# A change to a kernel

A Trainium2 kernel in raw Bass. Each change is traced through the code before it is run; then its result is given, and at the end why.

## The inputs

From the reference program:

~~~python
D_MODEL = 1024
BATCH = 1
SEQ = 2048
DEPTH = 1
CHUNK = 64
SB_BLOCK = 128
PLE_DIM = 256
MIX_WIDTH = D_MODEL
SB_WIDTH = MIX_WIDTH // 2
ML_WIDTH = MIX_WIDTH - SB_WIDTH
SB_HEADS = 8
SB_HEAD_DIM = SB_WIDTH // SB_HEADS
ML_HEADS = 4
ML_HEAD_DIM = ML_WIDTH // ML_HEADS
CONV_K = 4
EPS = 1e-6
SPLIT_SIZES = (SB_WIDTH, SB_WIDTH, SB_WIDTH, SB_WIDTH, ML_WIDTH, ML_WIDTH, ML_WIDTH, ML_WIDTH, ML_WIDTH, ML_HEADS, ML_HEADS)
N_IN = 4 * SB_WIDTH + 5 * ML_WIDTH + 2 * ML_HEADS
kernel_name = 'hybrid_stickbreaking_mlstm_block'
_drawn_inputs = setup_inputs
def setup_inputs(seed: int = 0) -> dict:
    key = jax.random.key(seed)
    ks = jax.random.split(key, 15)
    nrm = jax.random.normal
    f32 = jnp.float32
    return {
        'x': nrm(ks[0], (BATCH, SEQ, D_MODEL), f32),
        'p': nrm(ks[1], (DEPTH, BATCH, SEQ, PLE_DIM), f32),
        'pre_norm_w': 1.0 + 0.05 * nrm(ks[2], (DEPTH, D_MODEL), f32),
        'w_in': nrm(ks[3], (DEPTH, D_MODEL, N_IN), f32) * D_MODEL ** -0.5,
        'ml_conv_w': nrm(ks[4], (DEPTH, CONV_K, 2 * ML_WIDTH), f32) * CONV_K ** -0.5,
        'ml_conv_b': 0.02 * nrm(ks[5], (DEPTH, 2 * ML_WIDTH), f32),
        'ml_i_bias': 0.1 * nrm(ks[6], (DEPTH, ML_HEADS), f32),
        'ml_f_bias': jnp.linspace(3.0, 6.0, ML_HEADS, dtype=f32)[None, :] + 0.01 * nrm(ks[7], (DEPTH, ML_HEADS), f32),
        'sb_norm_w': 1.0 + 0.05 * nrm(ks[8], (DEPTH, SB_WIDTH), f32),
        'ml_norm_w': 1.0 + 0.05 * nrm(ks[9], (DEPTH, ML_WIDTH), f32),
        'w_out': nrm(ks[10], (DEPTH, MIX_WIDTH, D_MODEL), f32) * MIX_WIDTH ** -0.5,
        'post_norm_w': 1.0 + 0.05 * nrm(ks[11], (DEPTH, D_MODEL), f32),
        'ple_w_up': nrm(ks[12], (DEPTH, PLE_DIM, D_MODEL), f32) * PLE_DIM ** -0.5,
        'ple_w_gate': nrm(ks[13], (DEPTH, D_MODEL, D_MODEL), f32) * D_MODEL ** -0.5,
        'ple_b_gate': 0.02 * nrm(ks[14], (DEPTH, D_MODEL), f32),
    }
def setup_inputs(seed=0):
    import zlib
    import numpy as np
    out = dict(_drawn_inputs(seed))
    spreads = {}
    factors = {'ml_conv_b': 5.754, 'ml_i_bias': 64.0, 'ple_b_gate': 22.889}
    for name, (base, spread) in spreads.items():
        noise = np.random.default_rng([zlib.crc32(name.encode()), seed]).standard_normal(out[name].shape)
        drawn = base * np.exp(spread * noise) if base else spread * noise
        out[name] = __import__('jax').numpy.asarray(drawn.astype(out[name].dtype))
    for name, factor in factors.items():
        out[name] = (out[name] * factor).astype(out[name].dtype)
    return out
~~~

## The kernel

This version passes the check below. Parts that the changes do not touch are left out, as marked.

~~~python
from contextlib import ExitStack
import concourse.bass as bass
import concourse.mybir as mybir
P = 128
F32 = mybir.dt.float32
F32R = mybir.dt.float32r
BF16 = mybir.dt.bfloat16
ALU = mybir.AluOpType
ACT = mybir.ActivationFunctionType
AX = mybir.AxisListType
SEQ, D_MODEL, PLE = 2048, 1024, 256
SB_WIDTH, ML_WIDTH = 512, 512
SB_HEADS, SB_DIM = 8, 64
ML_HEADS, ML_DIM = 4, 128
CONV_K = 4
EPS = 1e-6
SB_SCALE = SB_DIM ** -0.5
ML_SCALE = ML_DIM ** -0.5
TOK = SEQ // P
KT = D_MODEL // P
GROUP = 512
TG = SEQ // GROUP
BANKS = 4
GATES = 2 * ML_HEADS
GATE_COL = 4 * SB_WIDTH + 5 * ML_WIDTH
EARLY = (2, 0, 1, 4, 5)
LATE = (6, 3, 8, 7)
GROUPS = len(EARLY)
MASKED = -1e30
BIG = 2.0 ** 100
LN_MAX = 40.0
def until(engine, semaphore, count):
# ... lines 33 to 39 stand in the diff
        sems = []
        def sem(name):
            sems.append(ctx.enter_context(nc.semaphore(name)))
            return sems[-1]
        ident = sb("a_ident", [P, P])
        cw = sb("conv_w", [P, 2 * TG, CONV_K])
        cb = sb("conv_b", [P, 2 * TG])
        pre_w = sb("pre_w", [P, D_MODEL])
        minus_half = sb("a_minus_half", [P, 1])
        eps = sb("a_eps", [P, 1])
        x_in = [sb(f"x_in{i}", [P, D_MODEL]) for i in range(2)]
        xn = [sb(f"xn{i}", [P, D_MODEL]) for i in range(2)]
        mean_sq = sb("a_mean_sq", [P, 2])
        mean_eps = sb("a_mean_eps", [P, 2])
        rstd = sb("a_rstd", [P, 2])
        uT_hi = sb("uT_hi", [P, KT, SEQ], F32R)
        uT_lo = sb("uT_lo", [P, KT, SEQ], F32R)
        wg_raw = sb("wg_raw", [P, KT, GATES])
        wg_pair = sb("wg_pair", [P, KT, 2 * GATES], F32R)
        wg_hi = sb("wg_hi", [P, KT, 2 * GATES], F32R)
# ... lines 60 to 65 left out
        pt = [ctx.enter_context(nc.psum_tensor(f"a_pt{i}", [P, GROUP], F32)) for i in range(2)]
        po = [ctx.enter_context(nc.psum_tensor(f"a_po{i}", [P, GROUP], F32)) for i in range(BANKS)]
# ... lines 68 to 88 left out
        evacuated = [sem(f"evacuated{i}") for i in range(BANKS)]
# ... lines 90 to 131 left out
        block = ctx.enter_context(nc.Block())
        @block.gpsimd
        def _(pool):
# ... lines 135 to 137 left out
            nc.gpsimd.memset(wg_hi[:, :, GATES:].bitcast(F32), 0.0).then_inc(wg_zeroed, 1)
# ... lines 139 to 141 left out
            for n in range(4):
                ks = slice(n * KT // 4, (n + 1) * KT // 4)
                pool.dma_start(w_raw[:, ks, :], w_view[:, ks, EARLY[0] * GROUP:(EARLY[0] + 1) * GROUP]).then_inc(first_w_loaded[n], 16)
            with nc.allow_non_contiguous_dma("eight gate columns"):
                pool.dma_start(wg_raw[:], w_view[:, :, GATE_COL:GATE_COL + GATES]).then_inc(wg_loaded, 16)
# ... lines 147 to 154 left out
            for g, columns in enumerate(EARLY[1:] + LATE[:1]):
                pool.wait_ge(w_lo_done, (g + 1) * KT)
                pool.dma_start(w_raw[:], w_view[:, :, columns * GROUP:(columns + 1) * GROUP]).then_inc(w_loaded, 16)
        @block.sync
        def _(sp):
# ... lines 160 to 163 left out
            def store_qk(n, t, rows, cols):
                i = t % 2
                sp.wait_ge(staged_hi[i], 2 * n + (t // 2 + 1))
                sp.dma_start(qk_hi[rows, cols], stage_hi[i][:, 0:GROUP].bitcast(F32)).then_inc(stored_hi[i], 16)
                sp.wait_ge(evacuated[t], n + 2)
                sp.dma_start(qk_lo[rows, cols], stage_lo[i][:].bitcast(F32)).then_inc(stored_lo[i], 16)
            def store_v(m, t):
# ... lines 171 to 173 left out
                sp.dma_start(v_pair[:, rows, 0, :].rearrange("h p d -> p h d"),
                             stage_hi[i][:, 0:GROUP].bitcast(F32).rearrange("p (h d) -> p h d", h=SB_HEADS))\
                    .then_inc(stored_hi[i], 16)
                sp.wait_ge(evacuated[t], n + 2)
                sp.dma_start(v_pair[:, rows, 1, :].rearrange("h p d -> p h d"),
# ... lines 179 to 185 left out
            sp.dma_start(pre_w[:], pre_norm_w.broadcast_to([P, D_MODEL])).then_inc(consts_loaded, 16)
# ... lines 187 to 190 left out
                for j in range(CONV_K):
                    sp.dma_start(cw[:, :, j], conv_w[j, :].rearrange("(c p) -> p c", p=P)).then_inc(conv_w_loaded, 16)
                sp.dma_start(cb[:], conv_b.rearrange("a (c p) -> p (a c)", p=P)).then_inc(conv_w_loaded, 16)
            def store_u(tile):
                for part, uT in enumerate((uT_hi, uT_lo)):
                    sp.dma_start(u_pair[tile, :, part, :, :], uT[:, :, tile * P:(tile + 1) * P].bitcast(F32))\
                        .then_inc(u_stored, 16)
            for m in range(2 * TG):
                for t in range(TG):
                    store_qk(m + TG, t, slice(m * P, (m + 1) * P), slice(t * GROUP, (t + 1) * GROUP))
                    if t % 2:
                        store_u(2 * m + t // 2)
            for m in range(2 * TG):
# ... lines 204 to 218 stand in the diff
                i = j % 2
                act.wait_ge(x_loaded[i], 32 * q + (16 * (j // 2) + 16))
                act.wait_ge(u_lo_done, 8 * q + (2 * j + 2))
                nc.scalar.activation(xn[i][:], x_in[i][:], ACT.Square, scale=D_MODEL ** -0.5,
                                     accum_out=mean_sq[:, i:i + 1]).then_inc(mean_sq_done, 1)
            def high(q, j):
                for h in range(2):
                    act.wait_ge(xpose_done, 8 * q + (2 * j + h + 1))
                    nc.scalar.copy(uT_hi[:, 4 * h:4 * h + 4, bass.ds((4 * q + j) * P, P)],
                                   pt[h][:].rearrange("p (k t) -> p k t", k=4)).then_inc(u_hi_done, 1)
            def split(g, ks=range(KT)):
                if g > 0:
                    act.wait_ge(w_loaded, 16 * g)
                for k in ks:
# ... lines 233 to 238 left out
                    nc.scalar.copy(w_hi[:, k, :], w_raw[:, k, :]).then_inc(w_hi_done, 1)
            def evacuate_hi(g, scale):
                def tile(m, t):
                    act.wait_ge(out_ready, 4 * m + (16 * g + t + 2))
                    act.wait_ge(stored_hi[t % 2], 32 * m + 16 * (2 * TG * g + t // 2 + 1))
                    act.wait_ge(evacuated[(t + 2) % BANKS], m + (TG * g + (1 if t < 2 else 2)))
                    nc.scalar.mul(stage_hi[t % 2][:, 0:GROUP], po[t][:], scale).then_inc(staged_hi[t % 2], 1)
                return tile
            def evacuate_conv(g):
# ... lines 248 to 251 left out
                def tile(m, t):
                    act.wait_ge(out_ready, 4 * m + (16 * g + t + 2))
                    act.wait_ge(halo_done, TG * m + (TG * TG * (g - 3) + t + 1))
                    nc.scalar.copy(conv_in[t % 2][:, HALO:], po[t][:]).then_inc(evacuated[t], 1)
# ... lines 256 to 274 left out
            for g, evacuate in ((1, evacuate_hi(1, -SB_SCALE)),
                                (2, evacuate_hi(2, 1.0)), (3, evacuate_conv(3)), (4, evacuate_conv(4))):
                if g == 2:
                    act.wait_ge(wg_loaded, 16)
                    nc.scalar.copy(wg_pair[:, :, 0:GATES], wg_raw[:]).then_inc(wg_hi_done, 1)
                    nc.scalar.copy(wg_hi[:, :, 0:GATES], wg_raw[:]).then_inc(wg_hi_done, 1)
                whole_group(act.Fori, evacuate, lambda ks: split(g + 1, ks))
            for t in (1, 3):
                act.wait_ge(out_ready, 16 * GROUPS + (t + 2))
                act.wait_ge(w_lo_done, (GROUPS + 1) * KT)
                nc.scalar.copy(w_raw[0:2 * GATES, t, :], po[t][0:2 * GATES, :]).then_inc(evacuated[t], 1)
        @block.vector
        def _(dve):
            for s, count in ([(x_read, 1), (x_read, 1), (u_lo_done, 4), (w_used, KT - 1), (out_ready, 1),
                              (tap_done, 2 * CONV_K)] +
                             [(s, 1) for s in evacuated + staged] +
# ... lines 291 to 305 left out
            def split(g, ks=range(KT)):
                for k in ks:
                    dve.wait_ge(w_hi_done, KT * g + (k + 1))
                    nc.vector.tensor_tensor(w_lo[:, k, :], w_raw[:, k, :], w_hi[:, k, :].bitcast(F32),
                                            ALU.subtract).then_inc(w_lo_done, 1)
            def evacuate_lo(g, factor):
                def tile(m, t):
                    dve.wait_ge(staged_hi[t % 2], 2 * m + (2 * TG * g + t // 2 + 1))
                    dve.wait_ge(stored_lo[t % 2], 32 * m + 16 * (2 * TG * g + t // 2 + 1))
                    nc.vector.scalar_tensor_tensor(out=stage_lo[t % 2][:], in0=po[t][:], scalar=factor,
                                                   in1=stage_hi[t % 2][:, 0:GROUP].bitcast(F32), op0=ALU.mult,
                                                   op1=ALU.subtract).then_inc(evacuated[t], 1)
                return tile
            def convolve(g):
                def tile(m, t):
# ... lines 321 to 327 left out
                    dve.wait_ge(evacuated[t], m + (TG * g + 2))
# ... lines 329 to 354 left out
            for g, evacuate in ((1, evacuate_lo(1, -SB_SCALE)),
                                (2, evacuate_lo(2, 1.0)), (3, convolve(3)), (4, convolve(4))):
                if g == 2:
                    dve.wait_ge(wg_hi_done, 1)
                    nc.vector.tensor_tensor(wg_pair[:, :, GATES:], wg_raw[:], wg_pair[:, :, 0:GATES].bitcast(F32),
# ... lines 360 to 366 left out
            for t in (0, 2):
                dve.wait_ge(out_ready, 16 * GROUPS + (t + 2))
                dve.wait_ge(w_lo_done, (GROUPS + 1) * KT)
                nc.vector.tensor_copy(w_raw[0:2 * GATES, t, :], po[t][0:2 * GATES, :]).then_inc(evacuated[t], 1)
        @block.tensor
        def _(pe):
            PARTS = ((1, 0), (0, 1), (0, 0))
# ... lines 374 to 382 left out
            def first_tile(q, j):
                pe.wait_ge(evacuated[j], q + 1)
                pe.wait_ge(u_lo_done, 8 * q + (2 * j + 2 + 4))
                final = 4 * q + j == TOK - 1
                for k in range(KT):
                    pe.wait_ge(w_lo_done, k + 1)
                    for n, (w_part, u_part) in enumerate(PARTS):
# ... lines 390 to 402 left out
            def group(g):
                for m in range(TG):
                    for t in range(BANKS):
                        pe.wait_ge(evacuated[t], TG * g + (m + 1))
                        first, final = (m, t) == (0, 0), (m, t) == (TG - 1, BANKS - 1)
                        for k in range(KT):
                            if first:
                                pe.wait_ge(w_lo_done, KT * g + (k + 1))
                            for n, (w_part, u_part) in enumerate(PARTS):
# ... lines 412 to 416 left out
                                mm.then_inc(w_used, 1)
                        mm.then_inc(out_ready, 1)
            with pe.Fori(1, GROUPS) as g:
                group(g)
            pe.wait_ge(wg_lo_done, 1)
            pe.wait_ge(wg_hi_done, 2)
            pe.wait_ge(wg_zeroed, 1)
            for t in range(TG):
                pe.wait_ge(evacuated[t], TG * GROUPS + 1)
                for k in range(KT):
                    for n, (w, u) in enumerate(((wg_hi, uT_lo), (wg_pair, uT_hi))):
                        mm = pe.matmul(po[t][0:2 * GATES, :], w[:, k, :], u[:, k, t * GROUP:(t + 1) * GROUP],
                                       start=(k == 0 and n == 0), stop=(k == KT - 1 and n == 1))
                mm.then_inc(out_ready, 1)
# ... lines 431 to 437 stand in the diff
        def sem(name):
            return ctx.enter_context(nc.semaphore(name))
        def psum(name, shape):
            return ctx.enter_context(nc.psum_tensor(name, shape, F32))
        BUFS, YS, PARTS, QS, US = 12, 4, 3, 3, 3
        units, jobs, groups, starts, ends, heads = [], [], [], [], [], []
        for head in range(SB_HEADS):
            heads.append(len(units))
            for group in range(TG):
                starts.append(len(units))
                for c in reversed(range(group + 1)):
                    for r in range(4):
                        keys = (r + 1) * P if c == group else GROUP
                        units.append((head, len(groups), r, c * GROUP, keys, c == group, c == 0))
                        r0 = r if c == group else 0
                        jobs.append((head, 4 * c + r, r0 * P, c == group and r == 0, c == 0 and r == 3))
                ends.append(len(units) - 1)
                groups.append((head, group))
        UNITS = len(units)
        heads.append(UNITS)
# ... lines 458 to 462 left out
        H_LAG, V_LAG, R_LAG, W_LAG, O_LAG, Y_LAG = 10, 12, 13, 14, 15, 16
# ... lines 464 to 491 left out
        kst = [kst_or_w, sb("kst1", [P, SEQ], F32R)]
        qst_hi = [sb(f"qst_hi{s}", [P, GROUP], F32R) for s in range(QS)]
        qst_lo = [sb(f"qst_lo{s}", [P, GROUP], F32R) for s in range(QS)]
        v = [v_or_qk, sb("b_v1", [P, TOK, 2 * SB_DIM], F32R)]
        buf = [sb(f"b_buf{s}", [P, GROUP]) for s in range(BUFS)]
        carry = sb("b_carry", [P, 8])
        aT = [sb(f"b_aT{s}", [P, GROUP]) for s in range(2)]
        a_hi = [sb(f"b_a_hi{s}", [P, GROUP], F32R) for s in range(PARTS)]
        a_lo = [sb(f"b_a_lo{s}", [P, GROUP], F32R) for s in range(PARTS)]
        o_sb = [sb(f"b_o_sb{s}", [P, GROUP]) for s in range(2)]
        y_out = [sb(f"b_y_out{s}", [P, 4, SB_DIM]) for s in range(2)]
        u_in = [t.rearrange("p (a k t) -> p a k t", a=2, k=KT) for t in spare]
        p_out = [sb(f"b_p_out{s}", [P, GROUP]) for s in range(2)]
        ident = sb("b_ident", [P, P])
        ident_b = sb("b_ident_b", [P, P], BF16)
        future = sb("b_future", [P, P], BF16)
        zeroed = sem("b_zeroed")
        consts_ready = sem("b_consts_ready")
# ... lines 510 to 516 stand in the diff
        ln_done = sem("ln_done")
        ends_masked = sem("ends_masked")
        future_hidden = sem("future_hidden")
        sp_done = sem("sp_done")
        seed_done = sem("seed_done")
        log_done = sem("log_done")
        carried = sem("carried")
        turned_done = sem("turned_done")
        aT_done = sem("aT_done")
        hi_done = sem("a_hi_done")
        lo_done = sem("a_lo_done")
        av_done = sem("av_done")
        o_copied = sem("o_copied")
        o_turned = sem("o_turned")
        o_read = sem("o_read")
        y_stored = [sem(f"y_stored{s}") for s in range(2)]
        u_loaded = [sem(f"b_u_loaded{s}") for s in range(US)]
# ... lines 534 to 543 left out
        raw = w_raw[:].rearrange("p k n -> p (k n)").rearrange("p (k n) -> p k n", n=D_MODEL)
        w_out_raw = [raw[:, k % 4, :] for k in range(KT)]
        def load_q(sp, n):
            head, group = groups[n]
            rows, cols, s = (slice(head * SB_DIM, (head + 1) * SB_DIM), slice(group * GROUP, (group + 1) * GROUP),
                             n % QS)
            for tile, part in ((qst_hi, qk_hi), (qst_lo, qk_lo)):
                sp.dma_start(tile[s][0:SB_DIM, :].bitcast(F32), part[rows, cols]).then_inc(q_loaded[s], 16)
                sp.dma_start(tile[s][SB_DIM:, :].bitcast(F32), part[rows, cols]).then_inc(q_loaded[s], 16)
        def load_k(sp, head, cols, loaded):
            rows = slice(SB_WIDTH + head * SB_DIM, SB_WIDTH + (head + 1) * SB_DIM)
            sp.dma_start(kst[head % 2][0:SB_DIM, cols].bitcast(F32), qk_hi[rows, cols]).then_inc(loaded, 16)
            sp.dma_start(kst[head % 2][SB_DIM:, cols].bitcast(F32), qk_lo[rows, cols]).then_inc(loaded, 16)
        def load_v(sp, head, tiles, loaded):
            rows = v_pair[head:head + 1, tiles.start * P:tiles.stop * P, :, :]
            sp.dma_start(v[head % 2][:, tiles, :].bitcast(F32), rows.rearrange("a (j p) b d -> p (a j) (b d)", p=P))\
                .then_inc(loaded, 16)
        def load_u(sp, f):
            sp.dma_start(u_in[f % US][:].bitcast(F32), u_pair[f % TOK]).then_inc(u_loaded[f % US], 16)
        H = ML_HEADS
        R = H * TOK
        g = GateRows(nc, ctx)
# ... lines 566 to 571 left out
        block = ctx.enter_context(nc.Block())
        @block.gpsimd
        def _(pool):
            for s in ended:
# ... lines 576 to 591 left out
            def split(m):
                cols = slice(jobs[m][2], GROUP)
# ... lines 594 to 599 left out
            def mlstm_constants():
# ... lines 601 to 609 left out
                for part in range(M_PARTS):
                    if part:
                        pool.wait_ge(g.sel_ready, part)
                    nc.gpsimd.affine_select(out=ml.sel[:], in_=ml.sel[:], compare_op=ALU.not_equal, fill=1.0,
                                            base=-part * H, pattern=[[-1, H], [0, P]], channel_multiplier=1)\
# ... lines 615 to 627 left out
        def _(sp):
            def store_y(n):
                head, group = groups[n]
                sp.wait_ge(o_read, n + 1)
                sp.dma_start(y_rows[group * GROUP:(group + 1) * GROUP, head * SB_DIM:(head + 1) * SB_DIM]
# ... lines 633 to 637 left out
            def load_late_w(n):
                until(sp, late_w_lo_done, KT * (n - 1))
                cols = slice(LATE[n] * GROUP, (LATE[n] + 1) * GROUP)
                sp.dma_start(w_raw[:], w_view[:, :, cols]).then_inc(late_w_loaded, 16)
            def load_mlstm(c):
                sp.wait_ge(late_stored[0], 16 * ((len(LATE) - 1) * TOK // 2 + 1))
                sp.wait_ge(late_stored[1], 16 * ((len(LATE) - 1) * TOK // 2 + 1))
                rows = slice(c * P, (c + 1) * P)
# ... lines 646 to 650 left out
            def step(n):
                if n in late_start:
                    f = late_start.index(n)
                    if f > 0 and f + US - 1 < TILES:
                        sp.wait_ge(late_done, f)
                        load_u(sp, f + US - 1)
# ... lines 657 to 661 left out
                if n - 1 in heads[1:] and heads.index(n - 1) + 1 < SB_HEADS:
                    sp.wait_ge(y_done, n - 1)
                    load_k(sp, heads.index(n - 1) + 1, slice(0, SEQ), k_loaded[(heads.index(n - 1) + 1) % 2])
                if n - V_LAG - 1 in heads[1:] and heads.index(n - V_LAG - 1) + 1 < SB_HEADS:
                    head = heads.index(n - V_LAG - 1) + 1
                    sp.wait_ge(av_done, n - V_LAG - 1)
                    load_v(sp, head, slice(0, TOK), v_loaded[head % 2])
# ... lines 669 to 680 left out
                if n == heads[SB_HEADS - 1] + V_LAG + 2:
                    sp.wait_ge(av_done, heads[SB_HEADS - 1])
                    for c in range(2):
                        sp.dma_start(ml.qk[c], ml_t[:, c * P:(c + 1) * P].rearrange("(j p) t -> p j t", p=P))\
                            .then_inc(ml.qk_loaded[c], 16)
                for k in range(4, KT):
                    if n == LATE_STEPS + (k - 4) // 2 + 1:
                        sp.wait_ge(w_out_lo_done, k - 3)
                        load_w_out(k)
            def load_gates():
                sp.wait_ge(gates_stored, 16 * TG)
                rows = gates_t.rearrange("(g h) (c t) -> g (h c) t", g=4, t=P)
                sp.dma_start(g.f_row[:], rows[1]).then_inc(g.f_loaded, 16)
                sp.dma_start(g.carry_row[:], rows[3]).then_inc(g.f_loaded, 16)
                sp.dma_start(g.floor_row[:], rows[2]).then_inc(g.i_loaded, 16)
                with nc.allow_non_contiguous_dma("eight biases"):
                    for h in range(H):
                        sp.dma_start(g.bias[h * TOK:(h + 1) * TOK, 1:2], ml_f_bias[0:1, h:h + 1].broadcast_to([TOK, 1]))\
                            .then_inc(g.f_loaded, 16)
                    sp.dma_start(g.i_row[:], rows[0]).then_inc(g.i_loaded, 16)
# ... lines 701 to 711 stand in the diff
                    load_q(sp, 2)
                    load_gates()
                if n == 12:
                    load_k(sp, 1, slice(0, SEQ), k_loaded[1])
                if n == 16:
                    load_v(sp, 1, slice(0, TOK), v_loaded[1])
                if n == GATE_PE[2]:
                    sp.wait_ge(g.parts, 5)
                    sp.dma_start(neg_m_rows.rearrange("a r t -> r a t"), ml.neg_m_parts[:]).then_inc(ml.neg_m_stored, 16)
                    other_loads(sp)
                step(n)
            for s in range(2):
                sp.wait_ge(y_stored[s], 16 * len(groups) // 2)
                sp.wait_ge(late_stored[s], 16 * TILES // 2)
        @block.tensor
        def _(pe):
# ... lines 728 to 732 left out
                    else:
                        pe.wait_ge(aT_done if kind == "job" else o_read, n + 1)
            def turn(m):
                tile = m // 4 * 4
                r0, key, slot = jobs[m][2] // P, m % 4 * P, slot_of_job[m]
                pe.wait_ge(log_done, tile + 4)
                free_turned(slot)
                for r in range(r0, 4):
                    mm = pe.transpose(turned[slot % 2][:, r * P:(r + 1) * P], buf[(tile + r) % BUFS][:, key:key + P],
                                      ident[:])
                mm.then_inc(turned_done, 1)
            def score(u):
                head, group, r, key0, keys, first, last = units[u]
# ... lines 746 to 754 stand in the diff
                q = slice(r * P, (r + 1) * P)
                out, k = y[u % YS][:, 0:keys], kst[head % 2][:, key0:key0 + keys]
                pe.matmul(out, qst_lo[group % QS][:, q], k, start=True, stop=False)
                pe.matmul(out, qst_hi[group % QS][:, q], k, start=False, stop=True).then_inc(y_done, 1)
            def hide_future(u):
                keys, first = units[u][4:6]
                if first:
                    pe.wait_ge(e_done, u + 1)
                    pe.matmul(y[u % YS][:, keys - P:keys], ident_b[:], future[:], start=False, stop=True,
                              skip_group_check=True).then_inc(future_hidden, 1)
            def times_v(m):
                head, block_of_keys, col, first, last = jobs[m]
                if m == 0:
                    pe.wait_ge(v_start_loaded, 16)
                if m == starts[1] or m in heads[1:]:
                    pe.wait_ge(v_loaded[head % 2], 16 * (head // 2) + 16)
                if first:
                    until(pe, o_copied, passed(ends, m))
                pe.wait_ge(lo_done, m + 1)
                pair = v[head % 2][:, block_of_keys, :]
                pe.matmul(o[:, col:], pair, a_lo[m % PARTS][:, col:], start=first, stop=False)
                pe.matmul(o[:, col:], pair, a_hi[m % PARTS][:, col:], start=False, stop=last).then_inc(av_done, 1)
            def turn_o(m):
                if m in ends:
                    k = ends.index(m)
                    slot = slot_of_out[k]
                    pe.wait_ge(o_copied, k + 1)
                    free_turned(slot)
                    for r in range(4):
                        mm = pe.transpose(turned[slot % 2][:, r * P:(r + 1) * P], o_sb[k % 2][:, r * P:(r + 1) * P],
                                          ident[:])
                    mm.then_inc(o_turned, 1)
# ... lines 787 to 794 stand in the diff
                    if n > 0 and t == 0 and part == 0:
                        pe.wait_ge(late_w_lo_done, KT * (n - 1) + k + 1)
                    u_part, w = ((0, w_lo), (1, w_hi), (0, w_hi))[part]
                    mm = pe.matmul(late[:], u_in[f % US][:, u_part, k, :], w[:, k, :], start=(i == 0),
                                   stop=(i == PASSES - 1))
                    if t == TOK - 1 and part == 2 and k < KT - 1:
                        mm.then_inc(late_w_used, 1)
                    if i == PASSES - 1:
                        mm.then_inc(late_done, 1)
            def gates_turned(i):
                slot = slot_of_gate[i]
                bank = turned[slot % 2]
                free_turned(slot)
                if i == 0:
# ... lines 809 to 816 left out
                else:
                    pe.wait_ge(g.act, 6)
                    for n, t in enumerate((g.a_row, g.carry_row, g.floor_row, g.key_row)):
# ... lines 820 to 841 left out
        def _(act):
# ... lines 843 to 847 left out
            def weights(m):
                cols = slice(jobs[m][2], GROUP)
# ... lines 850 to 853 left out
            def log_one_plus_exp(u):
                keys, first = units[u][4:6]
                cols = slice(0, keys - 1 if first else keys)
# ... lines 857 to 872 left out
            def split_w(n):
                for late_n in range(1, len(LATE)):
                    for k in range(KT):
                        if n == split_step(late_n, k) + 1:
# ... lines 877 to 881 left out
                            nc.scalar.copy(w_hi[:, k, :], w_raw[:, k, :]).then_inc(late_w_hi_done, 1)
# ... lines 883 to 888 left out
            def gates_exp(n):
                if n == 21:
                    act.wait_ge(g.dve, 1)
                    nc.scalar.activation(g.sp_row[:], g.f_row[:], ACT.Exp).then_inc(g.act, 1)
                if n == 22:
                    act.wait_ge(g.act, 1)
                    nc.scalar.activation(g.sp_row[:], g.sp_row[:], ACT.Ln, bias=1.0).then_inc(g.act, 1)
                if n == 37:
                    act.wait_ge(g.dve, 11)
                    nc.scalar.activation(g.chunk_decay[:], g.chunk_decay[:], ACT.Exp).then_inc(g.act, 1)
                if n == 40:
                    act.wait_ge(g.dve, 12)
                    nc.scalar.activation(g.key_row[:], g.a_row[:], ACT.Exp, bias=g.m_col[:, 1:2]).then_inc(g.act, 1)
                if n == 41:
                    act.wait_ge(g.dve, 14)
                    nc.scalar.activation(g.carry_row[:], g.m_row[:], ACT.Exp, bias=g.m_col[:, 0:1], scale=-1.0)\
                        .then_inc(g.act, 1)
# ... lines 906 to 913 stand in the diff
                    carry_over(n - C_LAG)
                if has(n - R_LAG):
                    copy_o(n - R_LAG)
                if has(n - X_LAG):
                    weights(n - X_LAG)
                if has(n - E_LAG):
                    log_one_plus_exp(n - E_LAG)
                if n + 1 in late_start[1:]:
                    read_late(late_start.index(n + 1) - 1)
                split_w(n)
                gates_exp(n)
                for k in range(KT):
                    if n == LATE_STEPS + k // 2:
                        split_w_out(k)
        @block.vector
        def _(dve):
# ... lines 930 to 940 left out
            def softplus(u):
                keys, first = units[u][4:6]
                cols = slice(0, keys - 1 if first else keys)
# ... lines 944 to 964 left out
            def gates(n):
# ... lines 966 to 1022 left out
                if n in (41, 42, 43):
                    part = n - 41
                    if part:
                        dve.wait_ge(g.parts, 2 * part)
                    else:
                        dve.wait_ge(g.dve, 13)
                    nc.vector.tensor_copy(ml.neg_m_parts[:, part, :], ml.neg_m_row[:]).then_inc(g.parts, 1)
                    if part < M_PARTS - 1:
                        dve.wait_ge(g.parts, 2 * part + 1)
                        nc.vector.tensor_tensor(ml.neg_m_row[:], ml.neg_m_row[:], ml.neg_m_parts[:, part, :],
# ... lines 1033 to 1042 left out
            def split_w(n):
                for late_n in range(1, len(LATE)):
                    for k in range(KT):
                        if n == split_step(late_n, k) + 2:
                            dve.wait_ge(late_w_hi_done, KT * (late_n - 1) + k + 1)
                            nc.vector.tensor_tensor(w_lo[:, k, :], w_raw[:, k, :], w_hi[:, k, :].bitcast(F32),
# ... lines 1049 to 1068 left out
def split_weights(nc, tiles, raw, hi, lo, loaded, hi_done, lo_done):
    N = len(raw)
    every = range(len(tiles))
    def load(sp, ks=every):
        for k in ks:
            until(sp, lo_done, k - N + 1)
            sp.dma_start(raw[k % N][:, 0:D_MODEL], tiles[k]).then_inc(loaded[k % N], 16)
    def high(act, ks=every):
        for k in ks:
            act.wait_ge(loaded[k % N], 16 * (k // N + 1))
            nc.scalar.copy(hi[k], raw[k % N][:, 0:D_MODEL]).then_inc(hi_done, 1)
    def low(dve, ks=every):
        for k in ks:
            dve.wait_ge(hi_done, k + 1)
            nc.vector.tensor_tensor(lo[k], raw[k % N][:, 0:D_MODEL], hi[k].bitcast(F32), ALU.subtract)\
# ... lines 1084 to 1087 left out
M_PARTS = 3
class MlstmBuffers:
    def __init__(self, nc, ctx, qk_slots):
        def sb(name, shape, dt=F32):
            return ctx.enter_context(nc.sbuf_tensor(name, shape, dt))
# ... lines 1093 to 1101 left out
        self.neg_m = sb("c_neg_m", [M_PARTS * H, SEQ], BF16)
        self.neg_m_stored = ctx.enter_context(nc.semaphore("neg_m_stored"))
        self.neg_m_loaded = ctx.enter_context(nc.semaphore("neg_m_loaded"))
# ... lines 1105 to 1111 left out
        self.norm_w_loaded = ctx.enter_context(nc.semaphore("c_norm_w_loaded"))
        self.qk_loaded, self.v_loaded, self.gates_loaded = (
            [ctx.enter_context(nc.semaphore(f"{name}{s}")) for s in range(2)]
            for name in ("c_qk_loaded", "c_v_loaded", "c_gates_loaded"))
class GateRows:
    def __init__(self, nc, ctx):
        def row(name, shape):
            return ctx.enter_context(nc.sbuf_tensor(name, shape, F32))
        def sem(name):
            return ctx.enter_context(nc.semaphore(name))
# ... lines 1122 to 1150 left out
def mlstm_and_output_projection(nc, ml, x, w_hi, w_lo, post_norm_w, ml_t, proj_n, y_rows,
                                residual, ring, ring_loaded, ring_tiles, h_stored):
    with ExitStack() as ctx:
        def sb(name, shape, dt=F32):
            return ctx.enter_context(nc.sbuf_tensor(name, shape, dt))
        def sem(name):
            return ctx.enter_context(nc.semaphore(name))
        def psum(name, shape):
            return ctx.enter_context(nc.psum_tensor(name, shape, F32))
# ... lines 1160 to 1164 left out
        post_w = sb("c_post_w", [P, D_MODEL])
# ... lines 1166 to 1173 left out
        y_in = [sb(f"c_y_in{s}", [P, SB_WIDTH]) for s in range(2)]
        x_in = [sb(f"c_x{s}", [P, D_MODEL]) for s in range(2)]
        h_out = [sb(f"c_h{s}", [P, D_MODEL]) for s in range(2)]
# ... lines 1177 to 1181 left out
        y = [sb(f"c_y{s}", [P, D_MODEL]) for s in range(2)]
        squares = sb("c_squares", [P, D_MODEL])
# ... lines 1184 to 1225 left out
        block = ctx.enter_context(nc.Block())
# ... lines 1227 to 1238 left out
        def tile(c):
            return bass.ds(c * P, P) if not isinstance(c, int) else slice(c * P, (c + 1) * P)
        def at(c):
            return bass.ds(c, 1) if not isinstance(c, int) else slice(c, c + 1)
# ... lines 1243 to 1245 left out
        def _(sp):
            def step(c, s):
                if has(c, 0) and not (isinstance(c, int) and c < 2):
                    until(sp, update_done, 2 * c - 2)
                    src = ml_t[:, tile(c)].rearrange("(j p) t -> p j t", p=P)
# ... lines 1251 to 1259 left out
                if isinstance(c, int) and c == 1:
                    sp.dma_start(post_w[:], post_norm_w.broadcast_to([P, D_MODEL])).then_inc(post_w_loaded, 16)
# ... lines 1262 to 1273 left out
            def prefetch(slots):
                for n in slots:
                    sp.dma_start(ring[n][:, 0:D_MODEL], ring_tiles[n]).then_inc(ring_loaded[n], 16)
# ... lines 1277 to 1282 left out
        def _(pe):
# ... lines 1284 to 1331 left out
            def project(d, s, n):
                until(pe, yT_lo_done, 2 * d + 2)
                until(pe, out_read, 2 * d - 1 + n)
                for k in range(KT):
                    for j, (yT, w) in enumerate(((yT_lo, w_hi), (yT_hi, w_lo), (yT_hi, w_hi))):
# ... lines 1337 to 1358 left out
        def _(act):
# ... lines 1360 to 1392 left out
            def square(b, s):
                act.wait_ge(y_loaded[s], loads(b, s, 16))
                until(act, ss_done, 2 * b)
                nc.scalar.activation(squares[:, 0:SB_WIDTH], y_in[s][:],
                                     ACT.Square, scale=SB_DIM ** -0.5).then_inc(squares_done, 1)
                until(act, ml_y_done, b + 1)
                nc.scalar.activation(squares[:, SB_WIDTH:], num[:, :, 0:ML_DIM], ACT.Square, scale=ML_DIM ** -0.5)\
                    .then_inc(squares_done, 1)
            def evacuate(d, s, n):
                until(act, out_done, 2 * d + n + 1)
                until(act, post_mean_done, 2 * d)
                nc.scalar.activation(junk[:, n, :], out[n][:], ACT.Square, scale=D_MODEL ** -0.5,
# ... lines 1405 to 1429 left out
        def _(pool):
            def head_norms(b, s):
# ... lines 1432 to 1438 left out
                nc.gpsimd.tensor_tensor(y[s][:, 0:SB_WIDTH], y[s][:, 0:SB_WIDTH], gates[s][:, 0:GROUP], ALU.mult)\
# ... lines 1440 to 1463 left out
        def _(dve):
# ... lines 1465 to 1474 left out
            def mean_squares(b):
                for n, (first, heads, width) in enumerate(((0, SB_HEADS, SB_DIM), (SB_WIDTH, H, ML_DIM))):
# ... lines 1477 to 1479 left out
                    nc.vector.tensor_reduce(ss[:, (0, SB_HEADS)[n]:(SB_HEADS, SB_HEADS + H)[n]],
                                            squares[:, first:first + heads * width]
                                            .rearrange("p (h d) -> p h d", h=heads), AX.X, ALU.add)\
                        .then_inc(ss_done, 1)
            def norm_heads(b, s):
                until(dve, rstd_done, b + 1)
                until(dve, y_turned, 2 * b - 2)
                nc.vector.tensor_tensor(y[s][:, 0:SB_WIDTH].rearrange("p (h d) -> p h d", h=SB_HEADS),
                                        y_in[s][:].rearrange("p (h d) -> p h d", h=SB_HEADS),
                                        rstd[:, 0:SB_HEADS].unsqueeze(2).broadcast_to([P, SB_HEADS, SB_DIM]),
                                        ALU.mult).then_inc(scaled_done, 1)
                until(dve, silu_done, b + 1)
                for h in range(H):
                    i = nc.vector.scalar_tensor_tensor(
                        out=y[s][:, SB_WIDTH + h * ML_DIM:SB_WIDTH + (h + 1) * ML_DIM], in0=num[:, h, 0:ML_DIM],
# ... lines 1495 to 1560 left out
def layer_embedding(nc, p, ple_b_gate, residual, result, gate_hi, gate_lo, up_lo, ring, ring_loaded, tiles, h_stored):
    with ExitStack() as ctx:
        def sb(name, shape, dt=F32):
            return ctx.enter_context(nc.sbuf_tensor(name, shape, dt))
        def sem(name):
            return ctx.enter_context(nc.semaphore(name))
        def psum(name, shape):
            return ctx.enter_context(nc.psum_tensor(name, shape, F32))
        PT = PLE // P
        LOADS = 4
        w_up_hi = sb("d_w_up_hi", [P, PT, D_MODEL], F32R)
        w_hi = [gate_hi[:, k, :] for k in range(KT)] + [w_up_hi[:, k, :] for k in range(PT)]
        w_lo = [gate_lo[:, k, :] for k in range(KT)] + [up_lo[:, k, :] for k in range(PT)]
        bias = sb("d_bias", [P, D_MODEL])
        ident = sb("d_ident", [P, P])
        h_in = [sb(f"d_h{q}", [P, D_MODEL]) for q in range(LOADS)]
# ... lines 1577 to 1579 left out
        gate = [sb(f"d_gate{s}", [P, D_MODEL]) for s in range(2)]
# ... lines 1581 to 1609 left out
        block = ctx.enter_context(nc.Block())
# ... lines 1611 to 1617 left out
        def _(sp):
# ... lines 1619 to 1627 left out
            sp.dma_start(bias[:], ple_b_gate.broadcast_to([P, D_MODEL])).then_inc(bias_loaded, 16)
# ... lines 1629 to 1642 left out
        def _(pe):
            def turn(n, j):
# ... lines 1645 to 1647 left out
                for i, (k0, count) in enumerate(PIECES):
# ... lines 1649 to 1654 left out
            def multiply(n, j, first):
                t, s = LOADS * n + j, j % 2
                until(pe, lo_done, 3 * t + 3)
                for b in range(4):
# ... lines 1659 to 1662 left out
                    half = slice(b % 2 * GROUP, (b % 2 + 1) * GROUP)
                    ks = range(KT) if b < 2 else range(KT, KT + PT)
                    for k in ks:
                        if first:
                            pe.wait_ge(w_lo_done, k + 1)
                        for i, (a, w) in enumerate(((hT_lo, w_hi), (hT_hi, w_lo), (hT_hi, w_hi))):
# ... lines 1669 to 1677 left out
        def _(act):
            act.preload_act_table_set("sigmoid_and_others")
            def high(n, j):
                t, s = LOADS * n + j, j % 2
                for i, (k0, count) in enumerate(PIECES):
# ... lines 1683 to 1685 left out
            def step(n, j):
# ... lines 1687 to 1689 left out
                for b in range(2):
                    half = slice(b * GROUP, (b + 1) * GROUP)
# ... lines 1692 to 1697 left out
        def _(dve):
            def low(n, j):
                t, s = LOADS * n + j, j % 2
                for i, (k0, count) in enumerate(PIECES):
# ... lines 1702 to 1706 left out
            def step(n, j):
                t, s = LOADS * n + j, j % 2
                until(dve, stored[s], 16 * (LOADS // 2 * n + j // 2))
                for b in range(2):
                    half = slice(b * GROUP, (b + 1) * GROUP)
# ... lines 1712 to 1716 left out
                for b in range(2):
                    half = slice(b * GROUP, (b + 1) * GROUP)
# ... lines 1719 to 1728 left out
def hybrid_block(nc, x, p, pre_norm_w, w_in, ml_conv_w, ml_conv_b, ml_i_bias, ml_f_bias, sb_norm_w, ml_norm_w,
# ... lines 1730 to 1732 left out
    qk_hi = scratch("qk_hi", [2 * SB_WIDTH, SEQ])
    qk_lo = scratch("qk_lo", [2 * SB_WIDTH, SEQ])
    ml_t = scratch("ml_t", [2 * ML_WIDTH, SEQ])
    proj_n = scratch("proj_n", [SEQ, len(LATE) * GROUP])
    v_pair = scratch("v_pair", [SB_HEADS, SEQ, 2, SB_DIM])
    u_pair = scratch("u_pair", [TOK, P, 2, KT, P])
    y_rows = scratch("y_rows", [SEQ, SB_WIDTH])
    gates_t = scratch("gates_t", [2 * GATES, SEQ])
    neg_m_rows = scratch("neg_m_rows", [M_PARTS, ML_HEADS * TOK, P], BF16)
    residual = scratch("residual", [SEQ, D_MODEL])
    with ExitStack() as ctx:
        def sb(name, shape, dt=F32):
            return ctx.enter_context(nc.sbuf_tensor(name, shape, dt))
        w_raw = sb("w_raw", [P, KT, GROUP])
        w_split = sb("w_split", [P, 2, KT, GROUP], F32R)
# ... lines 1748 to 1759 stand in the diff
        ple_tiles = [w[k * P:(k + 1) * P, :] for w in (ple_w_gate[0], ple_w_up[0]) for k in range(w.shape[0] // P)]
        h_stored = [ctx.enter_context(nc.semaphore(f"h_stored{n}")) for n in range(2)]
        w_out_tiles = [w_out[0][k * P:(k + 1) * P, :] for k in range(KT)]
        ml = MlstmBuffers(nc, ctx, qk_slots)
        raw = w_raw[:].rearrange("p k n -> p (k n)")
        ring = [raw[:, n * D_MODEL:(n + 1) * D_MODEL] for n in range(4)] + ml.gates
        def other_loads(sp):
            sp.wait_ge(ml.neg_m_stored, 16)
            sp.dma_start(ml.neg_m[:], neg_m_rows.rearrange("a (h c) t -> (a h) (c t)", h=ML_HEADS))\
                .then_inc(ml.neg_m_loaded, 16)
            with nc.allow_non_contiguous_dma("two norms' weights, a row tile in a column"):
                for n, w in enumerate((sb_norm_w, ml_norm_w)):
                    sp.dma_start(ml.norm_w[:, n * KT // 2:(n + 1) * KT // 2], w.rearrange("a (k p) -> p (a k)", p=P))\
                        .then_inc(ml.norm_w_loaded, 16)
# ... lines 1774 to 1780 stand in the diff
        layer_embedding(nc, p[0, 0], ple_b_gate, residual, out[0], w_out_hi, w_out_lo, up_lo, ring, ring_loaded,
                        ple_tiles, h_stored)
_INS = ['x', 'p', 'pre_norm_w', 'w_in', 'ml_conv_w', 'ml_conv_b', 'ml_i_bias', 'ml_f_bias', 'sb_norm_w', 'ml_norm_w',
        'w_out', 'post_norm_w', 'ple_w_up', 'ple_w_gate', 'ple_b_gate']
def kernel(**inputs):
    import numpy as np
    import concourse.bacc as bacc
    from concourse.bass_utils import run_bass_kernel_spmd
    nc = bacc.Bacc("TRN2", target_bir_lowering=False, num_devices=1)
    arrays, args = {}, []
    for name in _INS:
        a = np.ascontiguousarray(inputs[name])
        arrays[f"in_{name}"] = a
        args.append(nc.dram_tensor(f"in_{name}", a.shape, mybir.dt.from_np(a.dtype), kind="ExternalInput").ap())
    out = nc.dram_tensor("out", (1, SEQ, D_MODEL), F32, kind="ExternalOutput").ap()
    hybrid_block(nc, *args, out)
    return run_bass_kernel_spmd(nc, [arrays], core_ids=[0]).results[0]["out"]
~~~

## The check

Each version is built for the chip and then run in the instruction-level simulator with its race detector on. The run must end, and the outputs must be finite and agree with the reference within bounds. A version can fail by a data race, a semaphore race, a deadlock, NaN or inf, wrong values, a read of memory that it has not written, or a refusal by the build. The simulator fills memory that was never written with NaN and refuses most reads of bytes that still belong to an earlier tile.

## Change 1, to the kernel above

~~~diff
--- before.py
+++ after.py
@@ -33,7 +33,7 @@
     if not isinstance(count, int) or count > 0:
         engine.wait_ge(semaphore, count)
 def input_projection(nc, x, pre_norm_w, w_in, conv_w, conv_b, w_raw, w_hi, w_lo, qk_hi, qk_lo, v_pair, ml_t, u_pair,
-                     gates_t, gates_stored):
+                     gates_t, gates_stored, load_first):
     with ExitStack() as ctx:
         def sb(name, shape, dt=F32):
             return ctx.enter_context(nc.sbuf_tensor(name, shape, dt))
@@ -204,15 +204,16 @@
                 for t in range(TG):
                     sp.wait_ge(staged[t], m + 2)
                     sp.dma_start(ml_t[m * P:(m + 1) * P, t * GROUP:(t + 1) * GROUP], stage[t]).then_inc(stored[t], 16)
-            for t in range(TG):
-                sp.wait_ge(evacuated[t], GROUPS * TG + 2)
-                sp.dma_start(gates_t[:, t * GROUP:(t + 1) * GROUP], w_raw[0:2 * GATES, t, :]).then_inc(gates_stored, 16)
             for t in range(BANKS):
                 sp.wait_ge(stored[t], 16 * ((GROUPS - 3) * TG + 1))
             for i in range(2):
                 sp.wait_ge(stored_hi[i], 16 * (6 * TG + 1))
                 sp.wait_ge(stored_lo[i], 16 * (6 * TG + 1))
             sp.wait_ge(u_stored, 16 * 2 * TOK)
+            load_first(sp)
+            for t in range(TG):
+                sp.wait_ge(evacuated[t], GROUPS * TG + 2)
+                sp.dma_start(gates_t[:, t * GROUP:(t + 1) * GROUP], w_raw[0:2 * GATES, t, :]).then_inc(gates_stored, 16)
         @block.scalar
         def _(act):
             def square(q, j):
@@ -431,7 +432,7 @@
         return sems
 def attention_and_projection(nc, qk_hi, qk_lo, v_pair, u_pair, w_view, w_raw, w_hi, w_lo, spare, kst_or_w, v_or_qk, ml,
                              w_out_tiles, w_out_hi, w_out_lo, ml_t, y_rows, proj_n, ml_i_bias, ml_f_bias,
-                             gates_t, gates_stored, neg_m_rows, other_loads, ended):
+                             gates_t, gates_stored, first_k_loaded, first_u_loaded, neg_m_rows, other_loads, ended):
     with ExitStack() as ctx:
         def sb(name, shape, dt=F32):
             return ctx.enter_context(nc.sbuf_tensor(name, shape, dt))
@@ -510,7 +511,6 @@
         q_loaded = [sem(f"q_loaded{s}") for s in range(QS)]
         k_loaded = [sem(f"k_loaded{s}") for s in range(2)]
         v_loaded = [sem(f"b_v_loaded{s}") for s in range(2)]
-        k_start_loaded = sem("b_k_start_loaded")
         v_start_loaded = sem("b_v_start_loaded")
         y_done = sem("y_done")
         e_done = sem("e_done")
@@ -701,11 +701,11 @@
                     for h in range(H):
                         sp.dma_start(g.bias[h * TOK:(h + 1) * TOK, 0:1], ml_i_bias[0:1, h:h + 1].broadcast_to([TOK, 1]))\
                             .then_inc(g.i_loaded, 16)
-            load_k(sp, 0, slice(0, GROUP), k_start_loaded)
             load_q(sp, 0)
+            load_u(sp, 1)
             load_v(sp, 0, slice(0, 4), v_start_loaded)
             load_q(sp, 1)
-            load_k(sp, 0, slice(GROUP, SEQ), k_loaded[0])
+            load_u(sp, 2)
             load_v(sp, 0, slice(4, TOK), v_loaded[0])
             for n in range(STEPS):
                 if n == 4:
@@ -746,9 +746,9 @@
                 if u in starts:
                     pe.wait_ge(q_loaded[group % QS], 64 * (group // QS) + 64)
                 if u == 0:
-                    pe.wait_ge(k_start_loaded, 32)
-                if u == starts[1] or u in heads[1:]:
-                    pe.wait_ge(k_loaded[head % 2], 32 * (head // 2) + 32)
+                    pe.wait_ge(first_k_loaded, 32)
+                if u in heads[1:]:
+                    pe.wait_ge(k_loaded[head % 2], 32 * ((head + 1) // 2))
                 until(pe, log_done, u - YS + 1)
                 if u >= YS:
                     until(pe, carried, passed(carrying, u - YS + 1))
@@ -787,8 +787,10 @@
             def project(n):
                 f, passes = passes_of(n)
                 n, t = f // TOK, f % TOK
-                if passes[0] == 0:
-                    pe.wait_ge(u_loaded[f % US], 16 * (f // US) + 16)
+                if f == 0:
+                    pe.wait_ge(first_u_loaded, 16)
+                if passes[0] == 0 and f > 0:
+                    pe.wait_ge(u_loaded[f % US], 16 * (f // US) + (16 if f % US else 0))
                     until(pe, late_read, f)
                 for i in passes:
                     k, part = i // 3, i % 3
@@ -906,8 +908,6 @@
                 if n == 42:
                     act.wait_ge(g.dve, 15)
                     nc.scalar.activation(g.floor_row[:], g.floor_row[:], ACT.Exp).then_inc(g.act, 1)
-            for f in range(US):
-                load_u(act, f)
             act.preload_act_table_set("natural_log_exp_and_others")
             for n in range(STEPS):
                 if has(n - C_LAG):
@@ -1748,12 +1748,21 @@
         w_hi, w_lo = w_split[:, 0, :, :], w_split[:, 1, :, :]
         w_out_hi = w_split[:].rearrange("p a k n -> p (a k n)").rearrange("p (k n) -> p k n", k=KT)
         gates_stored = ctx.enter_context(nc.semaphore("gates_stored"))
+        first_k_loaded = ctx.enter_context(nc.semaphore("first_k_loaded"))
+        first_u_loaded = ctx.enter_context(nc.semaphore("first_u_loaded"))
+        with nc.sbuf_tensor("spare", [P, KT * D_MODEL], F32R) as spare:
+            pass
+        def load_first(sp):
+            for part, source in enumerate((qk_hi, qk_lo)):
+                sp.dma_start(spare[part * SB_DIM:(part + 1) * SB_DIM, 0:2 * D_MODEL].bitcast(F32),
+                             source[SB_WIDTH:SB_WIDTH + SB_DIM, :]).then_inc(first_k_loaded, 16)
+            sp.dma_start(spare[:, 2 * D_MODEL:4 * D_MODEL].bitcast(F32), u_pair[0]).then_inc(first_u_loaded, 16)
         ended = input_projection(nc, x[0], pre_norm_w, w_in[0], ml_conv_w[0], ml_conv_b, w_raw, w_hi, w_lo,
-                         qk_hi, qk_lo, v_pair, ml_t, u_pair, gates_t, gates_stored)
-        spare = sb("spare", [P, KT * D_MODEL], F32R)
+                         qk_hi, qk_lo, v_pair, ml_t, u_pair, gates_t, gates_stored, load_first)
+        sb("spare_held", [P, KT * D_MODEL], F32R)
         w_out_lo = spare[:].rearrange("p (k n) -> p k n", k=KT)
-        u_slots = [spare[:, k * D_MODEL:(k + 2) * D_MODEL] for k in (0, 2, 6)]
-        kst_or_w = spare[:, 4 * D_MODEL:6 * D_MODEL]
+        u_slots = [spare[:, k * D_MODEL:(k + 2) * D_MODEL] for k in (2, 4, 6)]
+        kst_or_w = spare[:, 0:2 * D_MODEL]
         v_or_qk = sb("v_or_qk", [P, TOK, 2 * SB_DIM], F32R)
         qk_slots = [v_or_qk[:, n * KT:(n + 1) * KT, :].rearrange("p j t -> p (j t)").bitcast(F32) for n in range(2)]
         ring_loaded = [ctx.enter_context(nc.semaphore(f"ring_loaded{n}")) for n in range(6)]
@@ -1774,7 +1783,7 @@
         w_view = w_in[0].rearrange("(k p) n -> p k n", p=P)
         attention_and_projection(nc, qk_hi, qk_lo, v_pair, u_pair, w_view, w_raw, w_hi, w_lo, u_slots, kst_or_w,
                                  v_or_qk, ml, w_out_tiles, w_out_hi, w_out_lo, ml_t, y_rows, proj_n, ml_i_bias, ml_f_bias,
-                                 gates_t, gates_stored, neg_m_rows, other_loads, ended)
+                                 gates_t, gates_stored, first_k_loaded, first_u_loaded, neg_m_rows, other_loads, ended)
         mlstm_and_output_projection(nc, ml, x[0], w_out_hi, w_out_lo, post_norm_w, ml_t, proj_n, y_rows, residual,
                                     ring, ring_loaded, ple_tiles, h_stored)
         up_lo = v_or_qk[:].rearrange("p j t -> p (j t)").rearrange("p (k n) -> p k n", n=D_MODEL)
~~~

### Trace

1. Hunks, in order.
- `input_projection` gains `load_first`.
- On its SP queue, the four gate stores (`w_raw` to `gates_t`, `gates_stored`) move behind the `stored`, `stored_hi`, `stored_lo` and `u_stored` waits, and `load_first(sp)` goes between.
- `attention_and_projection` gains `first_k_loaded` and `first_u_loaded`, and `k_start_loaded` goes.
- SP start loads: both `load_k(sp, 0, ...)` calls go; `load_u(sp, 1)` and `load_u(sp, 2)` come in.
- `score`: new wait for unit 0, the `starts[1]` wait goes, new count for later heads.
- `project`: tile 0 waits on `first_u_loaded`, the others on a new count.
- The ACT loop `load_u(act, f)` goes.
- Outer function: `spare` is allocated and released before the first phase, written by `load_first`, and its place held by `spare_held` afterwards. The u slots become columns 2, 4, 6 (times 1024) and `kst_or_w` becomes 0:2048.

2. Which bytes does `load_first` hit while the first phase owns them? `with nc.sbuf_tensor("spare", ...): pass` takes the offset X just after `w_split` and frees it, so the first phase's first buffer starts at X. In bytes per partition: `ident` 512, `cw` 8*4*4 = 128, `cb` 32, `pre_w` 4096, two scalars (at least 8 bytes): 4776. `x_in` ends near 12968, `xn[0]` near 17064, `xn[1]` near 21160. Then come small statistics and `uT_hi` (64 KiB). K fills 0 to 8192 and u tile 0 fills 8192 to 16384. Padding of the small tensors only moves `uT_hi` further up. So the overlap is `ident`, `cw`, `cb`, `pre_w`, the two scalars, `x_in` and part of `xn[0]`. This supposes that allocation grows upward as a stack, which the reuse of X by `spare_held` also needs.

3. Are those buffers dead? `pre_w`, `x_in`, `xn` and `ident` serve normalisation and transposes, which feed `uT_hi` and `uT_lo` through `u_hi_done` and `u_lo_done`; `x_in` also holds the `stage[t]` tiles, up to g = 4. The last first-group matmul waits for that work, and later groups follow. `cw` and `cb` serve the convolution up to g = 4. SP waits `stored[t] >= 16 * ((GROUPS - 3) * TG + 1)` = 144: eight stores of `stage[t]` plus the initial 16, each behind `staged[t]`. The last convolved tile is therefore finished, with its tap reads. The body of `convolve` is mostly left out, but its output goes through `staged`. The question closes on that wait.

4. The gate matmuls may still be running. They read `wg_hi`, `wg_pair`, `uT_hi` and `uT_lo`, all above byte 21160, where 16384 is the end of the write. PSUM and `w_raw` lie elsewhere. No overlap.

5. Is the DRAM source complete? K comes from rows 512:576 of `qk_hi` and `qk_lo`. Per parity there are 8 stores per group and 3 groups, so 24, and the waits ask 16 * 25 with the initial 16. `u_pair[0]`: 16 tiles times two parts = 32 stores, and the wait is 16 * 2 * 16 = 512. The Trainium skill (DMA page) says data has landed only once the full increment has arrived, and that queue order does not stand in for that. Both waits ask the full totals before `load_first`.

6. Gate stores later: `evacuated[t] >= 22` is met by increments that need nothing from these SP instructions, so the order adds no cycle. The second-phase user `load_gates` still waits `gates_stored >= 64`. Could `load_late_w(1)` overwrite `w_raw` first? It sits on the same SP queue behind that wait, assuming, as before, that the late load comes after the early steps; the step lines are partly left out and unchanged.

7. Does the second phase find the same contents? `kst[0]` is `spare[:, 0:2048]`. `load_first` puts `qk_hi` on partitions 0:64 and `qk_lo` on 64:128, as `load_k` does. `u_in[0]` is `spare[:, 2048:4096]` as (a k t), 2*8*128 = 2048. The source `u_pair[0]` is [128, 2, 8, 128], contiguous per partition, so the order agrees. The destination is given as [128, 2048] where `load_u` gives four dimensions. Element counts are equal at 262144. Whether the builder wants equal shapes in a DMA is not shown; the kernel does pass unequal views to `activation` (`squares[:, SB_WIDTH:]` against `num[:, :, 0:ML_DIM]`), which says nothing certain about DMA. This stays a small risk of refusal.

8. `spare_held` has the same size and dtype and is the first allocation after the first phase's stack closes, so it lands on X, and later buffers do not take those bytes. The outer semaphores live across both blocks and are not in `sems`, so the clearing of `ended` does not touch them.

9. K counts. Unit 0 waits 32 on `first_k_loaded`: two DMAs of 16, whole 2048 columns, so the `starts[1]` wait is not needed. Head 1: `k_loaded[1] >= 32`, its first load. Head 2: 32 * (3 // 2) = 32 on `k_loaded[0]`, now that slot's first load. Head 3: 64. Head 4: 64. Head 7: 32 * 4 = 128 on slot 1, the fourth load. All exact.

10. U counts, loads per slot. f = 0: `first_u_loaded >= 16`. f = 1 and 2: 16 each. f = 3: slot 0, 16 * 1 + 0 = 16, the first increment of that semaphore. f = 4: 32. f = 62: 16 * 20 + 16 = 336 on slot 2, its 21st load. f = 63: 336 on slot 0, loads 3, 6, ..., 63 = 21. The dropped `until(pe, late_read, 0)` was empty. The refill of slot 0 is `load_u(sp, 3)` behind `late_done >= 1`, so tile 0's reads are over. No two loads of a slot are in flight together.

11. `load_u(sp, 1)` and `load_u(sp, 2)` write bytes 16384 to 32768, the old `xn` and `uT_hi`. They are issued in the second block, after the first has ended, as the other start loads that reuse the first phase's space are.

12. The aliasing with `w_out_lo` moved: k = 0, 1 now lie on `kst[0]`, which they did not before, and k = 4, 5 on a u slot. Does a low-half write come too early? `w_out_hi` lies over `w_hi` and `w_lo`, which the late matmuls read to the last tile, so its ACT write has to follow the last `late_done`, and the DVE low write follows `w_out_hi_done`. That frees every u slot. `kst[0]` is last read by head 6, units 240 to 279 (40 per head). If the last late tile comes after unit 279, the in-order PE covers it. `LATE_STEPS` is left out; the late tiles are interleaved with the steps, and the K write moves only from `LATE_STEPS + 2` to `LATE_STEPS`. Nothing printed puts it before 280.

13. Weighing. No printed count or order fails. The riskiest new access is `load_first` writing 16 KiB over first-phase buffers; the `stored[t]` wait of 144 with `u_stored` at 512 closes it, and the 16384 limit keeps it off `uT_hi`. Left open are the unequal shapes of the u DMA, the use of the released handle, and the hidden `LATE_STEPS`. The forecast is a pass.

Verdict before the run: it passes the check (chance of passing: 82 in 100).

### Result

The version passed the check. It also gave the right result on a Trainium2 chip.

## Why change 1 passed

A near version deadlocked:

~~~text
DeadlockException: Deadlock detected!
simulate(): machine quiescent with 26 timeline(s) still parked — deadlock:
  core 0 I-11919: parked on SemWait { wait: SyncWait { sync_type: semaphore, id: 178, ant_name: Some("y_done"), wait_mode: sem_ge_imm, wait_value: Some(6), wait_reg: None }, receive_overhead_ns: 8 }
  core 0 I-15254: parked on SemWait { wait: SyncWait { sync_type: semaphore, id: 182, ant_name: Some("future_hidden"), wait_mode: sem_ge_imm, wait_value: Some(5), wait_reg: None }, receive_overhead_ns: 7 }
[cut]
~~~

From that version to this one:

~~~diff
--- before.py
+++ after.py
@@ -791,5 +791,5 @@
                     pe.wait_ge(first_u_loaded, 16)
                 if passes[0] == 0 and f > 0:
-                    pe.wait_ge(u_loaded[f % US], 16 * ((f + US - 1) // US) + (16 if f % US else 0))
+                    pe.wait_ge(u_loaded[f % US], 16 * (f // US) + (16 if f % US else 0))
                     until(pe, late_read, f)
                 for i in passes:
~~~

The count most easily broken is the wait for each u tile. Tile 0 now arrives on `first_u_loaded`, so `u_loaded[0]` loses one load, while slots 1 and 2 keep theirs. The passing line `16 * (f // US) + (16 if f % US else 0)` asks 16 for f = 1, 2 and 3, 32 for f = 4, and 336 for f = 62 and 63: exactly the loads made so far on that slot.

The near line used `(f + US - 1) // US`. It agrees for multiples of 3 but gives 16 * 1 + 16 = 32 for f = 1. `u_loaded[1]` has then had only tile 1's load. The next on that slot is tile 4, issued by `load_u(sp, f + US - 1)` with f = 2, behind `sp.wait_ge(late_done, f)`. That needs tile 1's matmuls, which sit behind the wait for 32: a cycle.

The PE queue stops there, so later scores and `hide_future` matmuls never issue. The message shows two of the instructions starved by this, parked on `y_done` for 6 and `future_hidden` for 5. The PE's own wait is likely among the cut entries. The rule comes from the code: a wait may ask only for increments whose issue does not depend on it.

The trace in hindsight. The forecast was right. Step 10 decided it, counting each slot's loads: 16 for f = 1 to 3, 32 for f = 4, 336 for f = 62 and 63. The passes, in the simulator and on the chip, settle step 7's doubt over unequal shapes in the u DMA and step 13's over the released handle. Steps resting on left-out lines or a guess: 2 and 8 (upward stack allocation), 3 (`convolve` body), 6 (late load position) and 12 (`LATE_STEPS` unprinted). The run bears these out only as far as this check and this chip run exercised them.

To carry over. When the first load of one ring slot moves to its own semaphore, recount every slot's wait for the first trip round the ring, and check that the load supplying the last increment does not itself wait on the work behind that wait.
